# A change to a kernel

A Trainium2 kernel in raw Bass. Each change is traced through the code before it is run; then its result is given, and at the end why.

## The inputs

From the reference program:

~~~python
D_MODEL = 1024
BATCH = 1
SEQ = 512
DEPTH = 1
N_BRANCH = 4
MIX = D_MODEL // 4
ML_HEADS = 4
ML_DH = MIX // ML_HEADS
ML_CHUNK = 64
GLA_HEADS = 4
GLA_DH = MIX // GLA_HEADS
GLA_RANK = 16
GLA_TAU = 16.0
GLA_CHUNK = 16
CONF_WIDTH = 31
SC_WIDTH = 3
FFN_WIDTH = 3
FFN_HIDDEN = ((8 * D_MODEL // 3 + 255) // 256) * 256
EPS = 1e-6
IN_SPLITS = (
    ("ml_q", MIX), ("ml_k", MIX), ("ml_v", MIX), ("ml_o", MIX),
    ("ml_i", ML_HEADS), ("ml_f", ML_HEADS),
    ("gla_q", MIX), ("gla_k", MIX), ("gla_v", MIX), ("gla_r", MIX), ("gla_a", GLA_RANK),
    ("conf", 2 * MIX),
    ("sc", 3 * MIX),
    ("gate", N_BRANCH * D_MODEL),
)
IN_WIDTH = sum(w for _, w in IN_SPLITS)
POOL_WIDTH = D_MODEL // 2
POOL_GROUPS = 4
POOL_GROUP_DIM = POOL_WIDTH // POOL_GROUPS
POOL_WINDOWS = (2, 4, 8, 16)
N_HEADS = 8
HEAD_DIM = 64
ATTN_WIDTH = N_HEADS * HEAD_DIM
ROT_DIM = HEAD_DIM // 4
ROPE_THETA = 500000.0
IDX_HEADS = 8
IDX_DIM = 64
TOPK_MAX = 256
Q_BLOCK = 128
def setup_inputs(seed=0):
    out = dict(first_inputs(seed))
    for name, value in second_inputs(seed + 1).items():
        if name != "x":
            out[name + "_2"] = value
    return out
def setup_inputs(seed=0):
    import zlib
    import numpy as np
    out = dict(_drawn_inputs(seed))
    spreads = {}
    factors = {'tm_post_g': 3.066,
     'cm_post_g': 3.112,
     'ml_i_bias': 64.0,
     'ml_norm_g': 7.443,
     'gla_a_bias': 6.866,
     'gla_norm_g': 6.089,
     'conf_dw_b': 8.0,
     'conf_ln_g': 6.412,
     'conf_ln_b': 34.152,
     'conf_out_b': 25.09,
     'merge_gate_b': 8.0,
     'conv_b_2': 4.422,
     'norm_mix_g_2': 2.955,
     'norm_ffn_g_2': 3.384}
    for name, (base, spread) in spreads.items():
        noise = np.random.default_rng([zlib.crc32(name.encode()), seed]).standard_normal(out[name].shape)
        drawn = base * np.exp(spread * noise) if base else spread * noise
        out[name] = __import__('jax').numpy.asarray(drawn.astype(out[name].dtype))
    for name, factor in factors.items():
        out[name] = (out[name] * factor).astype(out[name].dtype)
    return out
~~~

## The kernel

This version passes the check below. Parts that the changes do not touch are left out, as marked.

~~~python
import numpy as np
import concourse.bass as bass
from concourse import mybir
from contextlib import ExitStack
FP32 = mybir.dt.float32
F32R = mybir.dt.float32r
U32 = mybir.dt.uint32
ALU = mybir.AluOpType
ACT = mybir.ActivationFunctionType
AX = mybir.AxisListType
P = 128
D = 1024
# ... lines 13 to 17 left out
HD = 64
# ... lines 19 to 32 left out
ADA_SUMMED = 6
# ... lines 34 to 54 left out
CONSTS = [("ident", P), ("ones_d", P), ("ones_head", P), ("ones_mix", P), ("causal_st", P), ("causal_qk", P),
# ... lines 56 to 64 left out
def shape_constants():
# ... lines 66 to 72 left out
    put("ones_d", np.full((P, P), 1.0 / D))
# ... lines 74 to 95 left out
        self.bank, self.n, self.full = bank, n, None
# ... lines 97 to 118 left out
def program(nc, A, out):
    ctx = ExitStack()
    with ctx:
# ... lines 122 to 124 left out
        def sem(name):
            if name not in sems:
                sems[name] = ctx.enter_context(nc.semaphore(name))
            return sems[name]
# ... lines 129 to 148 left out
        bank = [ctx.enter_context(nc.psum_tensor(f"bank{b}", [P, 512], FP32)) for b in range(8)]
# ... lines 150 to 158 left out
        def const(name):
            at, n = CONST_AT[name]
            return cst[:, at:at + n]
# ... lines 162 to 164 left out
        ident = const("ident")
# ... lines 166 to 170 left out
        R = 2 * KT * S
# ... lines 172 to 219 left out
        x_sq, x1_sq, y1_rows = area(R, KT, S), area(0, KT, S), area(KT * S, TT, D)
        rows_of = lambda name: y1_rows if name == "wo" else y_rows
# ... lines 222 to 229 left out
        hi_done = sem("w_hi_done")
# ... lines 231 to 255 left out
        U, unit = {}, 0
        for name, n in [("sc", 3), ("conf", 2), ("ifa", 1), ("ml", 4), ("gate3", 4), ("y3", 1), ("gla", 4),
                        ("gate2", 4), ("y2", 1), ("gate0", 4), ("y0", 1), ("gate1", 4), ("y1", 1),
                        ("wo", 4), ("up1", FT), ("down1", FT // 2),
# ... lines 260 to 279 left out
        HALF = S // 2
        OUT_ORDER = [(d, 4 * b + c) for b in range(2) for d in (2, 3) for c in range(4)]
        TURN_BEHIND, MEAN_BEHIND = (2, 5), (3, 5)
        def half_of(b):
            return slice(b * HALF, (b + 1) * HALF)
        tiles, T = Tiles(), {}
# ... lines 286 to 328 left out
        for b in (7, 6, 5, 4, 0, 1, 2, 3):
            take("wo", (b,))
        for b in (7, 6, 5, 4):
            take("res1", (b,))
        take("ss2", HOLD)
        for b in (6, 0, 1, 6):
            take("res1", (b,))
        take("ss2", HOLD)
        for b in (5, 4, 2, 3):
            take("up1", (b,), 1, FT // 2)
# ... lines 339 to 369 left out
        for name, per, step in [(n, 2, 1) for n in ("sc", "conf", "ml", "gla", "gate0", "gate1", "gate2", "gate3", "q", "k",
                                                    "v", "iq", "gp", "ga", "wo2")] + \
                [("up1", 2, 2), ("up2", 2, 2), ("ifa", 1, 1), ("ikw", 1, 1), ("yp", 4, 1), ("ya", 4, 1)] + \
# ... lines 373 to 377 left out
        T["wo"][KT - 1].full = (w_used, U["wo"] + 4, 0)
        for m in range(2):
            T["pool"][2 + m].full = (w_used, U["pool"] + m + 1, 0)
        for k, t in enumerate(T["ss2"] + T["ss4"] + T["ss5"]):
# ... lines 382 to 391 left out
        def _(sp):
# ... lines 393 to 452 left out
            for k in range(4):
                row_unit(U["wo"] + k, A["w_o"][0], k * 2 * P)
            ffn_units("1", A["ffn_w_up"][0], A["ffn_w_down"][0])
            def rows_between(name, X, gather):
                for half in range(2):
                    for hh in range(2):
                        rows = X[hh * HD + half * 8:hh * HD + half * 8 + 8]
                        at = half * HD + hh * 32
                        if name == "ik":
                            if gather:
                                dst, src = turned[name][at:at + 32, :], rows.unsqueeze(1).broadcast_to([8, 4, S])
                            else:
                                dst, src = rows, turned[name][at:at + 32:4, :]
                        else:
                            dst, src = (turned[name][at:at + 32, :], rows) if gather else (rows, turned[name][at:at + 32, :])
                        sp.dma_start(dst, src).then_inc(sem(f"{name}_{'out' if gather else 'back'}"), 16)
            def rotary_out(name, X, last):
                wait_read(sp, last)
# ... lines 471 to 509 left out
        def _(pool):
# ... lines 511 to 523 left out
            def lo(u):
                pool.wait_ge(hi_done, u + 1)
                pool.tensor_tensor(w_lo[u % 2][:, :], raw[u % 2][:, :], w_hi[u % 2][:, :].bitcast(FP32), ALU.subtract)\
                    .then_inc(parted[u % 2], 1)
# ... lines 528 to 535 left out
            for n in range(MT * TT):
# ... lines 537 to 539 left out
                for hh in range(2):
                    h = 2 * t + hh
                    pool.tensor_tensor(tbuf[:, hh, :].rearrange("p (c d) -> p c d", c=CPT),
                                       gl_v[:, j, h * HD:(h + 1) * HD].unsqueeze(1).broadcast_to([P, CPT, HD]),
                                       const("chunk_of").unsqueeze(2).broadcast_to([P, CPT, HD]), ALU.mult)\
                        .then_inc(sem("gl_placed"), 1)
            lo(U["y2"])
            lo(U["wo"] + 2)
# ... lines 548 to 558 left out
            def conv1_done(k, part, i):
                wait_read(pool, T["up1"][2 * k + part], i)
# ... lines 561 to 587 left out
        def _(act):
# ... lines 589 to 786 left out
            log_and_exp()
            gla_squares(1)
            rsqrt(T["gl_ms"][1])
            split(U["y2"] + 1)
            act.wait_ge(w_used, U["y2"] + 1)
            for k in range(2):
                y_split(gl_k[:, k, :], 2 + k, 5 + k)
            def ada_more(b, c):
                for n in ADA_LOADED.get((b, c), ()):
                    if n >= 12:
                        act.wait_ge(sem("ada_turned"), n - 3)
                    ada_load(act, n)
            for b, used in ((0, "y2"), (1, "y0")):
                for c in range(4):
                    gate_step(f"gate{b}", c, b * KT, U[f"gate{b}"] + c, used)
                    ada_more(b, c)
                split(U[f"y{b}"] + 1)
                ada_more(b, 4)
            def merged_hi(n, cs=range(KT)):
                for c in cs:
                    act.wait_ge(sem("added"), KT * n + c + 1)
                    act.activation(h_hi[:, c, :], merged[:, c, :], ACT.Copy).then_inc(sem("h_hi"), 1)
            def summed_square(n, src):
                return act.activation(squared[:, n, :], src, ACT.Square)
            log_and_exp()
            merged_hi(2, range(4))
            y_sums, y_factor = fin_s[:, 0:2 * TT], fin_s[:, 2 * TT:3 * TT]
            def row_square(name, n):
                t = T[name][n]
                wait_full(act, t)
                act.activation(sq[:, n % 2, :], bank[t.bank][:, :], ACT.Square, accum_out=y_sums[:, n:n + 1]).then_inc(sem(f"{name}_sq"), 1)
            def row_factor(name, tt):
                r = y_factor[:, tt:tt + 1]
                act.wait_ge(sem(f"{name}_summed"), tt + 1)
                ch.link(act.activation(r, r, ACT.Ln, scale=1.0 / D, bias=eps))
                act.activation(r, r, ACT.Exp, scale=-0.5).then_inc(sem(f"{name}_rms"), 1)
            def row_scaled(name, tt):
                t = T[name][2 * tt]
                act.wait_ge(sem(f"{name}_rms"), tt + 1)
                release(act.activation(rows_of(name)[:, tt, 0:S], bank[t.bank][:, :], ACT.Copy, scale=y_factor[:, tt:tt + 1]), t)
            def rows(name, tt):
                row_square(name, 2 * tt)
                row_square(name, 2 * tt + 1)
                row_factor(name, tt)
            def x1_square(b, cs):
                for c in cs:
                    act.wait_ge(sem("x_ready"), KT + KT * b + c + 2)
                    act.activation(x1_sq[:, c:c + 2, half_of(b)], x[:, c:c + 2, half_of(b)], ACT.Square).then_inc(sem("x1_sq"), 1)
            def half_rsqrt(b):
                t, tok = T["ss2"][b], half_of(b)
                wait_full(act, t)
                ch.link(act.activation(rstd[:, tok], bank[t.bank][:, 0:HALF], ACT.Ln, bias=eps))
                release(act.activation(rstd[:, tok], rstd[:, tok], ACT.Exp, scale=-0.5), t)
            def ffn_hi(b, cs):
                for c in cs:
                    hn[0] += 1
                    act.wait_ge(sem("h_t"), hn[0])
                    act.activation(h_hi[:, c, half_of(b)], h_t[:, c % 4, :], ACT.Identity, bias=mod[:, 3 * KT + c:3 * KT + c + 1])\
                       .then_inc(sem("h_hi"), 1)
            def ffn_hi_pair(b, c):
                hn[0] += 2
                act.wait_ge(sem("h_t"), hn[0])
                for n in (c, c + 1):
                    kw = dict(scale=gain[:, 2, n:n + 1], bias=mod[:, 3 * KT + n:3 * KT + n + 1])
                    act.activation(h_32[:, n % 4, :], h_t[:, n % 4, :], ACT.Identity, **kw)
                    act.activation(h_hi[:, n, half_of(b)], h_t[:, n % 4, :], ACT.Identity, **kw).then_inc(sem("h_hi"), 1)
            split(U["wo"] + 1)
            merged_hi(2, range(4, KT))
            for k in (1, 2):
                split(U["wo"] + k + 1)
            rows("wo", 0)
            rows("wo", 1)
            row_scaled("wo", 1)
            act.wait_ge(w_used, U["y1"] + 1)
            act.wait_ge(loaded[1], loaded_at(U["up1"] + 1))
            act.activation(y_hi[:, :, :].rearrange("p a b -> p (a b)"), raw[1][:, :], ACT.Copy).then_inc(sem("ahead_hi"), 1)
            x1_square(0, (0, 2, 4, 6))
# ... lines 864 to 871 stand in the diff
            row_factor("wo", 3)
            ffn_hi(0, (2,))
            row_scaled("wo", 2)
            ffn_hi(0, (3,))
            row_scaled("wo", 3)
            for c in (4, 6):
                ffn_hi_pair(0, c)
# ... lines 879 to 887 stand in the diff
                def part_hi(d, i=0):
                    act.wait_ge(sem("hid" + n), 2 * d + 3 + i * 2)
                    if d >= 2:
                        act.wait_ge(w_used, down + d - 1 + i)
                    k = 2 * (d % 2)
                    act.activation(y_hi[:, k:k + 2, :].rearrange("p a b -> p (a b)"), work[:, bass.ds(i * (2 * S) + d * 2 * S, 2 * S)],
                                   ACT.Copy).then_inc(sem("down_hi" + n), 1)
                def up_units(i, last=False, begun=False):
                    if begun:
                        split(up + 2)
                    for k in range(2):
                        if not begun:
                            split(up + k + 1, i * 2, 2)
                        if last:
                            part_hi(k)
                        act.wait_ge(sem("hid" + n), i * 2 + 1)
                        for part in range(2):
                            t = T["up" + n][2 * k + part]
                            if deferred:
                                wait_read(act, t, i)
                                src = scaled[:, k, part, :]
                            else:
                                wait_full(act, t, i)
                                src = bank[t.bank][:, :]
                            at = COLUMN[taps[2]] + part * FT + k
                            kw = {}
                            if bias:
                                kw["bias"] = par[:, bass.ds(i * 2 + (COLUMN[bias] + part * FT + k), 1)]
                            act.activation(cbuf[:, k, part, :], src, ACT.Identity,
                                           scale=par[:, bass.ds(i * 2 + at, 1)], **kw).then_inc(sem("center" + n), 1)
                        if deferred:
                            act.wait_ge(sem("conv2"), i * 4 + (2 * k + 1))
                        else:
                            wait_read(act, T["up" + n][2 * k], i)
                        act.activation(cbuf[:, k, 0, :], cbuf[:, k, 0, :], ACT.Silu).then_inc(sem("silu" + n), 1)
                up_units(0, begun=True)
                with act.Fori(1, FT // 2 - 1) as i:
                    up_units(i)
                up_units(FT // 2 - 1, last=True)
                split(down + 1)
                split(down + 2)
                part_hi(2)
                with act.Fori(0, 4) as i:
                    for d in (2, 3):
                        split(down + d + 1, i * 2, 2)
                        part_hi(d + 1, i * 2)
                if down + FT // 2 < N_UNITS:
                    split(down + FT // 2)
            ffn("1", ("ffn_dw_w/0", "ffn_dw_w/1", "ffn_dw_w/2"), None)
            log_and_exp()
            def mixed_hi(b, cs):
                for c in cs:
                    act.wait_ge(sem("x_ready"), 3 * KT + KT * b + c + 1)
                    act.activation(h_hi[:, c, half_of(b)], x[:, c, half_of(b)], ACT.Identity, scale=col("norm_mix_g_2", c))\
                       .then_inc(sem("h_hi"), 1)
            def x_square(b, cs):
                for c in cs:
                    act.activation(x_sq[:, c:c + 2, half_of(b)], x[:, c:c + 2, half_of(b)], ACT.Square).then_inc(sem("x_sq"), 1)
            for tt in range(TT - 1):
                rows("down1", tt)
            row_square("down1", 2 * TT - 2)
            mixed_hi(0, (0, 1, 2))
            row_square("down1", 2 * TT - 1)
            mixed_hi(0, (3,))
            row_factor("down1", TT - 1)
            row_scaled("down1", TT - 1)
            mixed_hi(0, (4,))
            split(U["pool"] + 1)
            mixed_hi(0, (5,))
            x_square(0, (0, 2))
            mixed_hi(0, (6, 7))
            x_square(0, (4, 6))
            for c in range(0, KT, 2):
                mixed_hi(1, (c, c + 1))
                x_square(1, (c,))
# ... lines 963 to 1105 left out
        def _(pe):
            def weights_ready(u, i=0):
                pe.wait_ge(parted[u % 2], u // 2 + 1 + i)
            def three(dst, u, at, n, hi, lo, first, last, onto=False):
# ... lines 1110 to 1112 left out
                return pe.matmul(dst, w_lo[s][:, at:at + n], hi, start=False, stop=last, skip_group_check=onto)
            def three_of(dst, w_h, w_l, at, n, hi, lo, first, last, onto=False):
# ... lines 1115 to 1118 left out
                return pe.matmul(dst, w_l, hi, start=False, stop=last, skip_group_check=onto)
            def three_v(dst, u, at, n, hi, lo, first, last, onto=False):
# ... lines 1121 to 1123 left out
                return pe.matmul(dst, hi, w_lo[s][:, at:at + n], start=False, stop=last, skip_group_check=onto)
# ... lines 1125 to 1133 left out
            def column_unit(u, tl, kt=KT, hi=h_hi, lo=h_lo, j=0, rows=P, fresh=False, at=0):
                weights_ready(u, j)
                C = UNIT // kt
                for n, t in enumerate(tl):
                    wait_free(pe, t, j)
                    for k in range(kt):
                        if fresh and n == 0:
                            pe.wait_ge(sem("h_ready"), hseen[0] + k + 1)
                        mm = three(bank[t.bank][0:rows, :], u, k * C + (at + n) * P, rows, hi[:, k, :], lo[:, k, :], k == 0, k == kt - 1)
# ... lines 1143 to 1145 left out
            def fresh_units(u, tl, ks, first):
                for k in ks:
# ... lines 1148 to 1188 left out
            def mean_of_sum(t, parts, there=()):
                wait_free(pe, t)
                for n, src in enumerate(parts):
                    if there:
                        pe.wait_ge(*there[n])
                    mm = pe.matmul(bank[t.bank][:, :], const("ones_d"), src, start=n == 0, stop=n == len(parts) - 1)
# ... lines 1195 to 1234 left out
            done(pe.matmul(bank[t.bank][:, :], const("ones_d"), tbuf[:, 0, :], start=True, stop=True), t)
# ... lines 1236 to 1260 left out
            def conformer_mean(t, src, there):
                wait_free(pe, t)
                for c in range(MT):
                    pe.wait_ge(there, c + 1)
                    mm = pe.matmul(bank[t.bank][:, :], const("ones_mix"), src[:, c, :], start=c == 0, stop=c == MT - 1)
# ... lines 1266 to 1269 left out
            def ml_spread(h):
                t = T["ml_d"][h]
                wait_free(pe, t)
                done(pe.matmul(bank[t.bank][:, :], const("sel")[0:MH, h * P:(h + 1) * P], ml_nm[0:MH, :], start=True, stop=True), t)
# ... lines 1274 to 1339 left out
            def gla_scores(n):
                c, hh = divmod(n, 2)
                rows, t = slice(hh * HD, (hh + 1) * HD), T["gl_a"][n]
                wait_free(pe, t)
                pe.wait_ge(sem("gl_ks"), c + 1)
                for j in range(TT):
                    mm = pe.matmul(bank[t.bank][:, j * P:(j + 1) * P], gl_k[rows, c, j * P:(j + 1) * P],
                                   gl_q[rows, c, j * P:(j + 1) * P], start=True, stop=True)
                done(mm, t)
            def gla_within(n):
                c, hh = divmod(n, 2)
                rows, o = slice(hh * HD, (hh + 1) * HD), T["gl_o"][c]
                wait_read(pe, T["gl_a"][n])
                for j in range(TT):
                    mm = pe.matmul(bank[o.bank][rows, j * P:(j + 1) * P], gl_v[:, j, n * HD:(n + 1) * HD], gl_at[:, j, :],
                                   start=j == 0, stop=False, skip_group_check=True)
                mm.then_inc(sem("gl_at_used"), 1)
            def gla_before(c):
                o = T["gl_o"][c]
                pe.wait_ge(sem("gl_state"), c + 1)
                for k in range(1, NC):
                    for hh in range(2):
                        rows = slice(hh * HD, (hh + 1) * HD)
                        mm = pe.matmul(bank[o.bank][rows, k * GC:(k + 1) * GC], gl_u[rows, :, k - 1], gl_q[rows, c, k * GC:(k + 1) * GC],
                                       start=False, stop=k == NC - 1, skip_group_check=True)
                return mm
            def gla_result(c, tile):
                gla_scores(2 * c)
                gla_scores(2 * c + 1)
                column_part("gate2", tile, 0, 4)
                wait_free(pe, T["gl_o"][c])
                gla_within(2 * c)
                column_part("gate2", tile, 4, KT)
                gla_within(2 * c + 1)
                done(gla_before(c), T["gl_o"][c])
            def gla_mean_square(c):
                wait_read(pe, T["gl_o"][c])
                t = T["gl_ms"][c]
                wait_free(pe, t)
                done(pe.matmul(bank[t.bank][:, :], const("ones_head"), gl_sq, start=True, stop=True), t)
            for c in range(MT):
                wait_read(pe, T["gl_kdT"][c])
            for n in range(TT):
                gla_states(n)
            gla_result(0, 4)
            gla_states(TT)
            gla_mean_square(0)
            for n in range(TT + 1, 2 * TT):
                gla_states(n)
            gla_result(1, 7)
            gla_mean_square(1)
            branch_unit("y2", 2, 4)
            for k in range(2):
                for c in range(4):
                    column_unit(U[f"gate{k}"] + c, T[f"gate{k}"][2 * c:2 * c + 2])
                    for p in ADA_TURNED.get((k, c), ()):
                        ada_columns(T["ada1"][0], p, 8)
                branch_unit(f"y{k}", 2 * k, 6 + 2 * k)
                for p in ADA_TURNED[(k, 4)]:
                    ada_columns(T["ada1"][0], p, 8)
            def out_part(d, c):
                u, t = U["wo"] + d, T["wo"][c]
                tt, half = divmod(c, 2)
                if d == 0:
                    wait_free(pe, t)
                for q in range(2):
                    k = 2 * d + q
                    pe.wait_ge(sem("h_ready"), hseen[0] + k + 1)
                    mm = three_v(bank[t.bank][:, :], u, q * D + half * S, S, h_hi[:, k, tt * P:(tt + 1) * P], h_lo[:, k, tt * P:(tt + 1) * P],
                                 k == 0, k == KT - 1)
                if d == 3:
                    done(mm, t)
                return mm
            def rows_turned(name, res, b, ns=range(4)):
                for i in ns:
                    if i == ns[0]:
                        for n in range(4 * b, 4 * b + 4):
                            wait_read(pe, T[name][n])
                    t = T[res][4 * b + i]
                    wait_free(pe, t)
                    for c in (2 * i, 2 * i + 1):
                        for m in range(2):
                            at = (c % 2) * HALF + m * P
# ... lines 1423 to 1433 stand in the diff
                for c in range(KT):
                    mm = out_part(d, c)
                mm.then_inc(w_used, 1)
            weights_ready(U["wo"] + 2)
            for d, c in OUT_ORDER:
                if (d, c) == (3, 0):
                    weights_ready(U["wo"] + 3)
                mm = out_part(d, c)
                if (d, c) == (2, KT - 1):
                    mm.then_inc(w_used, 1)
                if (d, c) == TURN_BEHIND:
                    rows_turned("wo", "res1", 0)
                if (d, c) == MEAN_BEHIND:
                    half_mean(0)
            hseen[0] += KT
            def ffn(n, behind=None):
                up, down = U["up" + n], U["down" + n]
                def up_part(b, m, ks):
                    weights_ready(up + m)
                    for k in ks:
                        pe.wait_ge(sem("h_ready"), hseen[0] + KT * b + k + 1)
                        for part in range(2):
                            t = T["up1"][2 * m + part]
                            if b == 0 and k == 0:
                                wait_free(pe, t)
                            hi, lo = (y_hi, y_lo) if m else (w_hi[up % 2], w_lo[up % 2])
                            mm = three_of(bank[t.bank][:, half_of(b)], hi, lo, k * 256 + part * P, P, h_hi[:, k, half_of(b)], h_lo[:, k, half_of(b)],
                                          b == 0 and k == 0, b == 1 and k == KT - 1, True)
                            if b == 1 and k == KT - 1:
                                done(mm, t)
                if n == "1":
                    up_part(0, 0, range(4))
                    rows_turned("wo", "res1", 1)
                    up_part(0, 1, range(4))
                    up_part(0, 0, range(4, KT))
                    up_part(0, 1, range(4, 6))
                    half_mean(1)
                    for p in range(20, 24):
                        ada_columns(T["ada2"][0], p, 20)
                    up_part(0, 1, range(6, KT))
                    for m in range(2):
                        up_part(1, m, range(KT))
                    hseen[0] += 2 * KT
                else:
                    fresh_unit(up, T["up2"][0:2])
                    pe.wait_ge(sem("sq_added"), 6)
                    pe.wait_ge(sem("x5_sq"), 8)
                    mean_of_sum(T["ss5"][0], (acc, squared[:, KT - 1, :]))
                    column_unit(up + 1, T["up2"][2:4])
                with pe.Fori(1, FT // 2) as i:
                    for k in range(2):
                        column_unit(up + k, T["up" + n][2 * k:2 * k + 2], j=i)
                def down_unit(d, i=0, first=False, last=False, behind=None):
                    u = down + d
                    weights_ready(u, i)
                    pe.wait_ge(sem("down_lo" + n), d + 1 + i * 2)
                    onto = n == "2"
                    if first and onto:
                        pe.wait_ge(sem("x_ready"), 6 * KT)
                    for c, t in enumerate(T["down" + n]):
                        tt, half = divmod(c, 2)
                        tok = slice(tt * P, (tt + 1) * P)
                        if first:
                            wait_free(pe, t)
                        if first and onto:
                            for m in range(4):
                                pe.matmul(bank[t.bank][:, m * P:(m + 1) * P], x[:, 4 * half + m, tok], ident, start=m == 0, stop=False,
                                          is_transpose=True, skip_group_check=True)
                        for q in range(2):
                            k = 2 * (d % 2) + q
                            mm = three_v(bank[t.bank][:, :], u, q * D + half * S, S, y_hi[:, k, tok], y_lo[:, k, tok],
                                         first and q == 0 and not onto, last and q == 1, onto)
                        if last:
                            done(mm, t)
                        if behind:
                            behind(c)
                    if not last:
# ... lines 1511 to 1516 left out
                down_unit(10, last=True, behind=behind)
# ... lines 1518 to 1521 left out
            def pool_part(b, k, m):
# ... lines 1523 to 1526 left out
                for n in range(2):
                    mm = three(bank[t.bank][:, half_of(n)], u, k * 256 + n * P, P, h_hi[:, k, half_of(b)], h_lo[:, k, half_of(b)],
# ... lines 1529 to 1542 left out
            for ks in (range(4), range(4, KT)):
                for m in range(2):
                    for k in ks:
# ... lines 1546 to 1551 left out
            for tt in range(TT):
                mm = pe.matmul(bank[t.bank][:, tt:tt + 1], x_sq[:, 0, tt * P:(tt + 1) * P], const("ones_d")[:, 0:1], start=True, stop=True)
# ... lines 1554 to 1572 left out
            column_unit(U["ikw"], T["ikw"], rows=P)
# ... lines 1574 to 1667 left out
        def _(dve):
            ch = Chain(dve, "dve_step")
            def lo(u, i=0):
                dve.wait_ge(hi_done, u + 1 + i)
                dve.tensor_tensor(w_lo[u % 2][:, :], raw[u % 2][:, :], w_hi[u % 2][:, :].bitcast(FP32), ALU.subtract)\
                   .then_inc(parted[u % 2], 1)
# ... lines 1674 to 1699 left out
            def ada_sum(n, unit):
# ... lines 1701 to 1703 left out
                last = ADA_SUMMED if n < 4 else KT
                ch.link(dve.tensor_scalar(unit[:, 0, :], unit[:, 0, :], c_act[:, 0:1], None, ALU.mult))
                for k in range(1, last):
                    ins = dve.scalar_tensor_tensor(out=unit[:, 0, :], in0=unit[:, k, :], scalar=c_act[:, k:k + 1], in1=unit[:, 0, :],
                                                   op0=ALU.mult, op1=ALU.add)
                    if k < last - 1:
# ... lines 1710 to 1838 left out
            def ml_mask(h):
# ... lines 1840 to 1843 left out
                dve.tensor_tensor(ml_masked[:, h % 2, :].rearrange("p (j t) -> p j t", j=TT), bank[t.bank][:, :].rearrange("p (j t) -> p j t", j=TT),
                                  const("causal_st").unsqueeze(1).broadcast_to([P, TT, P]), ALU.add).then_inc(sem("ml_masked"), 1)
# ... lines 1846 to 1910 left out
            def gated(name, bias=None, first=False, last=False, low_at=None):
                for c in range(KT):
# ... lines 1913 to 1928 left out
                    if last and c >= 2:
# ... lines 1930 to 1935 left out
            for c in range(MT):
# ... lines 1937 to 1941 left out
                ch.link(dve.tensor_tensor_scan(gl_bs[:, c, :], const("chunk_reset"), gl_bs[:, c, :], 0.0, ALU.mult, ALU.add))
# ... lines 1943 to 1983 left out
            for c in range(MT):
# ... lines 1985 to 1994 left out
                for j in range(TT):
                    wait_read(dve, T["gl_u"][c * TT + j])
                flat = lambda a: a.rearrange("p e k -> p (e k)")
                dve.tensor_tensor_scan(flat(gl_u[:, :, :]), flat(gl_ab[:, :, :]), flat(gl_u[:, :, :]), 0.0, ALU.mult, ALU.add)\
                   .then_inc(sem("gl_state"), 1)
                if c:
                    gla_norm(0)
                for hh in range(2):
                    n = 2 * c + hh
                    if n == 1:
                        lo(U["gate2"] + 3)
                    t = T["gl_a"][n]
                    wait_full(dve, t)
                    if n:
                        dve.wait_ge(sem("gl_at_used"), n)
                    release(dve.copy_predicated(gl_at[:, :, :], const("block_causal").bitcast(U32).unsqueeze(1).broadcast_to([P, TT, P]),
                                                bank[t.bank][:, :].rearrange("p (a b) -> p a b", a=TT)), t)
            gla_norm(1)
            gated("y2", "conf_out_b", low_at=U["gate0"])
            for k in range(2):
                y_lo_of(gl_k[:, k, :], 2 + k, 7 + k)
            def sums(*parts):
                for n in parts:
                    ada_sum(n, ada_place(n))
            lo(U["gate0"] + 1)
            sums(8, 9)
            lo(U["gate0"] + 2)
            sums(10, 11)
            lo(U["gate0"] + 3)
            sums(12, 13)
            lo(U["y0"])
            gated("y0", low_at=U["gate1"])
            lo(U["gate1"] + 1)
            sums(14, 15)
            lo(U["gate1"] + 2)
            sums(16, 17)
            lo(U["gate1"] + 3)
            sums(18, 19)
            lo(U["y1"])
            sums(20, 21)
            ada_out(T["ada1"][0], 2 * KT, 3 * KT)
            wait_read(dve, T["ada1"][0])
            ch.tick(dve.tensor_tensor(gain[:, 1, :], mod[:, 2 * KT:3 * KT], col("tm_post_g", 0, KT), ALU.mult))
            ch.tick(dve.scalar_tensor_tensor(out=gain[:, 2, :], in0=mod[:, 4 * KT:5 * KT], scalar=1.0, in1=col("cm_pre_g", 0, KT),
                                             op0=ALU.add, op1=ALU.mult))
            dve.wait_ge(ch.sem, ch.n)
            gated("y1", last=True, low_at=U["wo"])
            lo(U["wo"] + 1)
            for c in (KT - 2, KT - 1):
                merged_low(c)
            sums(22, 23)
            lo(U["wo"] + 3)
            an = [0]
            def add_square(n):
                if n > 1:
                    dve.wait_ge(sem("sq_added"), an[0])
                dve.tensor_tensor(acc, squared[:, 0, :] if n == 1 else acc, squared[:, n, :], ALU.add).then_inc(sem("sq_added"), 1)
                an[0] += 1
            y_sums, y_factor = fin_s[:, 0:2 * TT], fin_s[:, 2 * TT:3 * TT]
            def row_sum(name, tt):
                dve.wait_ge(sem(f"{name}_sq"), 2 * tt + 2)
                dve.tensor_tensor(y_factor[:, tt:tt + 1], y_sums[:, 2 * tt:2 * tt + 1], y_sums[:, 2 * tt + 1:2 * tt + 2], ALU.add)\
                   .then_inc(sem(f"{name}_summed"), 1)
            def row_scaled(name, tt, halves=(0, 1)):
                dve.wait_ge(sem(f"{name}_rms"), tt + 1)
                for half in halves:
                    t = T[name][2 * tt + half]
                    release(dve.tensor_scalar(rows_of(name)[:, tt, half * S:(half + 1) * S], bank[t.bank][:, :], y_factor[:, tt:tt + 1], None, ALU.mult), t)
            def x_gained(res, k, b, c):
                i, m = divmod(c, 2)
                t = T[res][4 * b + i]
                wait_full(dve, t)
                dve.scalar_tensor_tensor(out=x[:, c, half_of(b)], in0=bank[t.bank][:, m * HALF:(m + 1) * HALF], scalar=gain[:, k, c:c + 1],
                                         in1=x[:, c, half_of(b)], op0=ALU.mult, op1=ALU.add).then_inc(sem("x_ready"), 1)
                if m:
# ... lines 2070 to 2081 stand in the diff
                dve.scalar_tensor_tensor(out=h_t[:, c % 4, :], in0=x[:, c, half_of(b)], scalar=gain[:, 2, c:c + 1], in1=rstd[:, half_of(b)],
                                         op0=ALU.mult, op1=ALU.mult).then_inc(sem("h_t"), 1)
            def ffn_pair(b, c):
                dve.wait_ge(sem("h_ready"), hn[0])
                dve.tensor_tensor(h_t[:, c % 4:c % 4 + 2, :], x[:, c:c + 2, half_of(b)], rstd[:, half_of(b)].unsqueeze(1).broadcast_to([P, 2, HALF]),
                                  ALU.mult).then_inc(sem("h_t"), 2)
            def ffn_pair_lo(b, c):
                hn[0] += 2
                dve.wait_ge(sem("h_hi"), hn[0])
                dve.tensor_tensor(h_lo[:, c:c + 2, half_of(b)], h_32[:, c % 4:c % 4 + 2, :], h_hi[:, c:c + 2, half_of(b)].bitcast(FP32),
                                  ALU.subtract).then_inc(sem("h_ready"), 2)
            def ffn_lo(b, c):
                hn[0] += 1
                dve.wait_ge(sem("h_hi"), hn[0])
                dve.scalar_tensor_tensor(out=h_lo[:, c, half_of(b)], in0=h_t[:, c % 4, :], scalar=mod[:, 3 * KT + c:3 * KT + c + 1],
                                         in1=h_hi[:, c, half_of(b)].bitcast(FP32), op0=ALU.add, op1=ALU.subtract).then_inc(sem("h_ready"), 1)
            for tt in range(2):
                row_sum("wo", tt)
                row_scaled("wo", tt, (0, 1) if tt == 0 else (1,))
# ... lines 2101 to 2108 stand in the diff
            ffn_lo(0, 0)
            row_sum("wo", 3)
            ffn_t(0, 2)
            ffn_lo(0, 1)
            ffn_t(0, 3)
            ffn_lo(0, 2)
            row_scaled("wo", 2, (1,))
            ffn_lo(0, 3)
            row_scaled("wo", 3, (1,))
            for c in (4, 6):
                ffn_pair(0, c)
                for n in range(c - 4, c - 2):
                    x_gained("res1", 1, 1, n)
# ... lines 2122 to 2137 stand in the diff
                deferred = n == "2"
                def part_lo(d, i=0):
                    dve.wait_ge(sem("down_hi" + n), d + 1 + i)
                    k = 2 * (d % 2)
                    flat = lambda a: a[:, k:k + 2, :].rearrange("p a b -> p (a b)")
                    dve.tensor_tensor(flat(y_lo), work[:, bass.ds(i * (2 * S) + d * 2 * S, 2 * S)], flat(y_hi).bitcast(FP32),
                                      ALU.subtract).then_inc(sem("down_lo" + n), 1)
                def up_units(i, last=False, begun=False):
                    if begun:
                        lo(up + 2)
                    for k in range(2):
                        if not begun:
                            lo(up + k + 1, i * 2)
                        if last:
                            part_lo(k)
                        if deferred:
                            for part in range(2):
                                t = T["up2"][2 * k + part]
                                wait_full(dve, t, i)
                                release(dve.tensor_tensor(scaled[:, k, part, :], bank[t.bank][:, :], rstd[:, :], ALU.mult), t)
                        for tap in (1, 0):
                            for part in range(2):
                                t, c = T["up" + n][2 * k + part], cbuf[:, k, part, :]
                                src = scaled[:, k, part, :] if deferred else bank[t.bank][:, :]
                                if tap:
                                    dve.wait_ge(sem("center" + n), i * 4 + (2 * k + part + 1))
                                else:
                                    dve.wait_ge(sem("tap" + n), i * 4 + (2 * k + part + 1))
                                w = par[:, bass.ds(i * 2 + (COLUMN[taps[tap]] + part * FT + k), 1)]
                                back = 2 - tap
                                ins = dve.scalar_tensor_tensor(out=c[:, back:S], in0=src[:, 0:S - back], scalar=w,
                                                               in1=c[:, back:S], op0=ALU.mult, op1=ALU.add)
                                if tap:
                                    ins.then_inc(sem("tap" + n), 1)
                                elif deferred:
                                    ins.then_inc(sem("conv2"), 1)
                                else:
                                    release(ins, t)
                up_units(0, begun=True)
                if n == "1":
                    ada_out(T["ada2"][0], 5 * KT, KT)
                    wait_read(dve, T["ada2"][0])
                    ch.link(dve.tensor_tensor(gain[:, 3, :], mod[:, 5 * KT:6 * KT], col("cm_post_g", 0, KT), ALU.mult))
                with dve.Fori(1, FT // 2 - 1) as i:
                    up_units(i)
                up_units(FT // 2 - 1, last=True)
                lo(down + 1)
                lo(down + 2)
                part_lo(2)
                with dve.Fori(0, 4) as i:
                    for d in (2, 3):
                        lo(down + d + 1, i * 2)
                        part_lo(d + 1, i * 2)
                if down + FT // 2 < N_UNITS:
                    lo(down + FT // 2)
            ffn("1", ("ffn_dw_w/0", "ffn_dw_w/1"))
            def low_part(c, gains, tok=slice(0, S)):
                hn[0] += 1
                dve.wait_ge(sem("h_hi"), hn[0])
                dve.scalar_tensor_tensor(out=h_lo[:, c, tok], in0=x[:, c, tok], scalar=gains[:, c:c + 1], in1=h_hi[:, c, tok].bitcast(FP32),
                                         op0=ALU.mult, op1=ALU.subtract).then_inc(sem("h_ready"), 1)
            def mixed_low(b, c):
                low_part(c, col("norm_mix_g_2", 0, KT), half_of(b))
            for tt in range(TT - 1):
                row_sum("down1", tt)
                row_scaled("down1", tt)
            x_gained("res", 3, 0, 0)
            x_gained("res", 3, 0, 1)
            mixed_low(0, 0)
            x_gained("res", 3, 0, 2)
            mixed_low(0, 1)
            x_gained("res", 3, 0, 3)
            mixed_low(0, 2)
            row_sum("down1", TT - 1)
            mixed_low(0, 3)
# ... lines 2213 to 2234 left out
            for m in range(2):
                for b in range(2):
                    t = T["pool"][2 * b + m]
                    wait_full(dve, t)
                    release(dve.tensor_tensor(pooled[:, 2 * m:2 * m + 2, 16 + b * HALF:16 + (b + 1) * HALF],
                                              bank[t.bank][:, :].rearrange("p (a b) -> p a b", a=2),
                                              rstd[:, half_of(b)].unsqueeze(1).broadcast_to([P, 2, HALF]), ALU.mult), t)
            for t in T["pool"]:
                wait_read(dve, t)
            def window_mean(g):
# ... lines 2245 to 2250 left out
                pc = const("pool_count")[:, g * 16:(g + 1) * 16]
# ... lines 2252 to 2274 left out
            def rotate(name):
                r, sin = turned[name], const("rope_sin")
# ... lines 2277 to 2279 left out
                ch.link(dve.tensor_tensor(r, r, const("rope_cos"), ALU.mult))
                ch.link(dve.tensor_tensor(r, r, turn_part, ALU.add))
                dve.nop().then_inc(sem(f"{name}_turned"), 1)
            def index_sum(p):
# ... lines 2284 to 2296 left out
                if h0 + 2 == NH2:
                    ch.link(dve.tensor_tensor(acc[:, qt * P:N], acc[:, qt * P:N], const("causal_qk"), ALU.add))
# ... lines 2299 to 2309 left out
            ch.link(dve.tensor_copy(masks[0], const("causal_qk")))
# ... lines 2311 to 2488 left out
~~~

## The check

Each version is built for the chip and then run in the instruction-level simulator with its race detector on. The run must end, and the outputs must be finite and agree with the reference within bounds. A version can fail by a data race, a semaphore race, a deadlock, NaN or inf, wrong values, a read of memory that it has not written, or a refusal by the build. The simulator fills memory that was never written with NaN and refuses most reads of bytes that still belong to an earlier tile.

## Change 1, to the kernel above

~~~diff
--- before.py
+++ after.py
@@ -864,8 +864,8 @@
             split(U["up1"])
             act.nop().then_inc(hi_done, 1)
             rows("wo", 2)
+            half_rsqrt(0)
             row_square("wo", 6)
-            half_rsqrt(0)
             ffn_hi(0, (0,))
             row_square("wo", 7)
             ffn_hi(0, (1,))
@@ -879,9 +879,9 @@
                 x1_square(1, (c - 4,))
             x1_square(1, (4, 6))
             half_rsqrt(1)
-            ffn_hi(1, (0, 1))
-            for c in (2, 4, 6):
-                ffn_hi_pair(1, c)
+            for c in (0, 4):
+                ffn_hi(1, (c, c + 1))
+                ffn_hi_pair(1, c + 2)
             def ffn(n, taps, bias):
                 up, down = U["up" + n], U["down" + n]
                 deferred = n == "2"
@@ -1423,11 +1423,13 @@
                             mm = pe.transpose(bank[t.bank][:, at:at + P], rows_of(name)[:, 2 * b + m, c * P:(c + 1) * P], ident)
                     done(mm, t)
             def half_mean(b):
-                t = T["ss2"][b]
+                t, ks = T["ss2"][b], (range(2), (0, 1, 4, 5, 6, 7))[b]
                 pe.wait_ge(sem("x1_sum"), b + 1)
                 wait_free(pe, t)
-                for k in range(2):
-                    mm = pe.matmul(bank[t.bank][:, 0:HALF], const("ones_d"), x1_sq[:, k, half_of(b)], start=k == 0, stop=k == 1)
+                for k in ks:
+                    if k >= 2:
+                        pe.wait_ge(sem("x1_sq"), 4 * b + k // 2 + 1)
+                    mm = pe.matmul(bank[t.bank][:, 0:HALF], const("ones_d"), x1_sq[:, k, half_of(b)], start=k == 0, stop=k == ks[-1])
                 mm.then_inc(sem("ss_done"), 1)
             for d in range(2):
                 weights_ready(U["wo"] + d)
@@ -2070,12 +2072,13 @@
                     dve.wait_ge(sem("x_ready"), k * KT + KT * b + c + 1)
                     dve.nop().then_inc(read[t.bank], 1)
             def x1_sum(b):
-                for k in range(1, 4):
+                last = (3, 1)[b]
+                for k in range(1, last + 1):
                     dve.wait_ge(sem("x1_sq"), 4 * b + k + 1)
                     if k > 1:
-                        dve.wait_ge(sem("x1_added"), 2 * b + k - 1)
+                        dve.wait_ge(sem("x1_added"), k - 1)
                     ins = dve.tensor_tensor(x1_sq[:, 0:2, half_of(b)], x1_sq[:, 0:2, half_of(b)], x1_sq[:, 2 * k:2 * k + 2, half_of(b)], ALU.add)
-                    ins.then_inc(sem("x1_added" if k < 3 else "x1_sum"), 1)
+                    ins.then_inc(sem("x1_added" if k < last else "x1_sum"), 1)
             def ffn_t(b, c):
                 if b or c >= 4:
                     dve.wait_ge(sem("h_ready"), hn[0])
@@ -2101,8 +2104,8 @@
             for c in range(KT):
                 x_gained("res1", 1, 0, c)
             x1_sum(0)
+            lo(U["up1"])
             row_sum("wo", 2)
-            lo(U["up1"])
             wait_read(dve, T["ss2"][0])
             ffn_t(0, 0)
             ffn_t(0, 1)
@@ -2122,16 +2125,20 @@
                 ffn_pair_lo(0, c)
             for c in range(4, KT):
                 x_gained("res1", 1, 1, c)
-            x1_sum(1)
+                if c == 5:
+                    x1_sum(1)
             wait_read(dve, T["ss2"][1])
             ffn_t(1, 0)
             ffn_t(1, 1)
             ffn_lo(1, 0)
             ffn_pair(1, 2)
             ffn_lo(1, 1)
-            for c in (4, 6):
-                ffn_pair(1, c)
-                ffn_pair_lo(1, c - 2)
+            ffn_t(1, 4)
+            ffn_pair_lo(1, 2)
+            ffn_t(1, 5)
+            ffn_lo(1, 4)
+            ffn_pair(1, 6)
+            ffn_lo(1, 5)
             ffn_pair_lo(1, 6)
             def ffn(n, taps):
                 up, down = U["up" + n], U["down" + n]
~~~

### Trace

1. Hunks in order.
   - ACT: `half_rsqrt(0)` moves ahead of `row_square("wo", 6)`. It touches `rstd` half 0, the bank of `ss2[0]` and the ACT chain.
   - ACT: half 1 becomes `ffn_hi` 0,1; pair 2,3; `ffn_hi` 4,5; pair 6,7. It touches `h_t`, `h_32`, `h_hi` and the semaphores `h_t` and `h_hi`.
   - PE: `half_mean(1)` sums six columns of `x1_sq` and gains waits on `x1_sq`.
   - DVE: `x1_sum(1)` does one add instead of three; the `x1_added` wait is renumbered.
   - DVE: `lo(U["up1"])` goes ahead of `row_sum("wo", 2)`.
   - DVE: `x1_sum(1)` moves to just after `c == 5`, and the half-1 sequence is rewritten to match ACT.

2. Can `half_rsqrt(0)` wait on something that needs `row_square("wo", 6)`? `OUT_ORDER` runs d=2 and d=3 for c 0..3, then d=2 c 4..7, then d=3 c 4..7. `half_mean(0)` is issued after (3,5), while `wo[6]` is finished by (3,6). So `ss2[0]` does not depend on `wo[6]` or its square. `half_mean(0)` waits `x1_sum` 1 and a free bank; both come from the DVE's half-0 `x_gained` and `x1_sum(0)`, which stand before the moved lines. `rows("wo", 2)`, ahead of `half_rsqrt(0)`, uses `wo[4]` and `wo[5]`, complete by (3,5). No cycle appears here.

3. Does `lo(U["up1"])` before `row_sum("wo", 2)` make a cycle? ACT runs `split(U["up1"])`, the nop, then `rows("wo", 2)`, whose `row_factor` waits `wo_summed` 3.
   The DVE's `lo` waits `hi_done` at up1+1, which precedes that wait in ACT order.
   up1 is wo+4, the same parity as wo+2. The body of `split` is left out, but `w_used` for wo+2 is raised at (2,7), before (3,4), and no later DVE line is needed to reach it: `rows_turned("wo", "res1", 0)` at (2,5) needs reads of `wo` 0..3, done earlier.
   After `lo`, the DVE does `row_sum`, which waits `wo_sq` 6 from `row_square` 4 and 5, then ACT proceeds to `half_rsqrt(0)` and the DVE's `wait_read` on `ss2[0]` is met. The `w_lo` write keeps the same wait on `hi_done` that it had.

4. `half_mean(0)` and `x1_sum(0)`: `ks` is `range(2)`, so start is at 0 and stop at 1, with no new waits. `x1_sum(0)` has `last` 3: waits on `x1_sq` of 2, 3, 4; the k=2 add waits `x1_added` 1 and k=3 waits 2. Increments of `x1_added` come at k=1 and k=2, and `x1_sum` reaches 1 at k=3. The counts agree.

5. `x1_sum(1)`: `last` 1, so k=1 only, waiting `x1_sq` 4+1+1 = 6. ACT's `x1_square(0, ...)` gave 4; `x1_square(1, (0,))` gives 5 and `(2,)` gives 6. Columns 2:4 are added into 0:2, and `x1_sum` becomes 2. `x1_added` stays at 2, and no printed wait asks for more.
   Does every column enter the mean? PE sums 0, 1 (holding 0+2 and 1+3), 4, 5, 6, 7. All eight are covered once, scaled by `ones_d`, start at k=0, stop at `ks[-1]` = 7. The order of fp32 addition changes, but not the sum beyond rounding.

6. Are the new PE reads ordered after their writes? k=4 and 5 wait 4+2+1 = 7; k=6 and 7 wait 4+3+1 = 8. ACT's `x1_square(1, (4, 6))` raises exactly 7 after columns 4,5 and 8 after columns 6,7. Only ACT raises `x1_sq` in the printed code, and the Trainium skill's PSUM page says ScalarE's queue is strict FIFO. Columns 0 and 1 are covered by `x1_sum` 2.
   The group is alone in its bank until stop: the waits fall inside it, yet PE issues nothing else meanwhile. Other open groups belong to `up1`, on banks 5, 4, 2, 3. The value of `HOLD` is left out; `wait_free` still guards the bank.

7. Does the early `x1_sum(1)` deadlock? It needs `x1_sq` 6, whose ACT write waits `x_ready` 8+8+2+2 = 20, that is `x_gained` half 1 c=3, done inside the DVE's `for c in (4, 6)` loop. ACT reaches that square after `ffn_hi_pair(0, 6)`, whose `ffn_pair(0, 6)` is also earlier on the DVE. Columns 4,5 need `x_ready` 22 (c=5, before `x1_sum(1)`), and 6,7 need 24 (c=7, right after). PE waiting in `half_mean(1)` blocks none of these: `rows_turned("wo", "res1", 1)` has already been issued. It completes.

8. What may overwrite `x1_sq` columns 4..7 of half 1 while PE still reads them? Formerly the DVE read them. `half_rsqrt(1)` waits `ss2[1]` full, signalled on the last matmul through `ss_done`; the DVE's half-1 h work waits for that, and the second half of `up1`, hence all of the FFN's hidden output, lies behind it. The Trainium skill's TensorE page says matmuls complete in program order, so one increment on the last covers the six. Some Pool and SP lines are left out; the printed ones show no earlier overwrite.

9. Half-1 rings by hand, with B each semaphore's own base count. `h_t` has four slots, c%4.
   - `ffn_t` 0 and 1 wait `h_ready` B and raise `h_t` to B+2. ACT's hi 0,1 raise `h_hi` to B+2.
   - `ffn_lo` 0 waits `h_hi` B+1 and gives `h_ready` B+1. `ffn_pair` 2 waits B+1 and raises `h_t` to B+4. `ffn_lo` 1 gives B+2.
   - `ffn_t` 4 waits `h_ready` B+2 and rewrites slot 0. Its old readers, hi 0 and lo 0, are done by B+1. `h_t` is B+5.
   - `ffn_pair_lo` 2 waits `h_hi` B+4, after ACT's pair 2,3, giving `h_ready` B+4.
   - `ffn_t` 5 waits B+4 and rewrites slot 1, whose readers ended by B+2. `h_t` is B+6.
   - `ffn_lo` 4 waits `h_hi` B+5, after ACT's `ffn_hi` 4, which waited `h_t` B+5. `h_ready` is B+5.
   - `ffn_pair` 6 waits B+5 and rewrites slots 2,3, read only by ACT's pair 2,3, finished by `h_hi` B+4. `h_t` is B+8.
   - `ffn_lo` 5 and `ffn_pair_lo` 6 end at `h_ready` B+8.

10. Could ACT's pair 6 overwrite `h_32` slots 2,3 before `ffn_pair_lo` 2 has read them? ACT waits `h_t` B+8, raised by `ffn_pair` 6, which waited `h_ready` B+5, beyond the B+4 that `ffn_pair_lo` 2 raised. Ordered.
    PE's `h_ready` waits count columns in the order 0..7, and the DVE raises them in that order.

11. Do columns 4 and 5 keep their values in the new form? `ffn_t` multiplies x by `gain[:, 2, c]` and `rstd`; `ffn_hi` adds `mod` 3*KT+c without a scale; `ffn_lo` adds the same shift and subtracts `h_hi`. The pair form applied the gain on ACT instead. They agree mathematically, and gain and shift are not both applied twice.

12. Weighing: no cycle, miscount or lost column was found. The riskiest new access is PE's read of `x1_sq` columns 4..7 of half 1, closed on the write side by `pe.wait_ge(sem("x1_sq"), 4 * b + k // 2 + 1)`. What remains is the left-out Pool and SP code that might reuse that area. The forecast is that the version passes.

Verdict before the run: it passes the check (chance of passing: 92 in 100).

### Result

The version failed with a semaphore race.

~~~text
SemaphoreRace: DVE (I-9406) waits for semaphore $102 w_hi_done >= 39, which can be met by Activation (I-1270) (incremented it to 39) and also by Activation (I-1271) (incremented it to 40): on hardware the wait may pass after either.
~~~

## Trying a fix

Counting `U` gives `wo` = 34 and `up1` = 38, so the DVE's wait is the one in `lo(U["up1"])`, at 38 + 1 = 39. Activation's increment to 39 is likely that of `split(U["up1"])`, whose body is left out; the one to 40 is the `act.nop()` after it. A sequencer nop does not wait for an earlier engine instruction to complete, so it may count first and open the wait while `w_hi` is unfinished. Formerly `row_sum("wo", 2)` waited `wo_sq` 6 first, raised by squares behind both increments. Moving `lo` ahead removed that cover. Step 3 checked only that `hi_done` arrives. The repair can order the nop after the counted increment. An Activation wait before the nop does this at the source and keeps the DVE's early `lo`. No other printed nop raises `hi_done`.

~~~diff
--- before.py
+++ after.py
@@ -863,4 +863,5 @@
             x1_square(0, (0, 2, 4, 6))
             split(U["up1"])
+            act.wait_ge(hi_done, U["up1"] + 1)
             act.nop().then_inc(hi_done, 1)
             rows("wo", 2)
~~~

Activation now waits for 39 before its nop gives 40, so the uncounted increment is ordered after the one that the DVE's wait counts. The added wait depends only on Activation's own earlier work, so it adds no cycle, and no semaphore count changes. The `x1_sq`, `h_t`, `h_hi` and `h_ready` counts recount correctly. The remaining risk is a fault hidden behind this one, mainly in the new `x1_sq` reads or in left-out code. Chance of passing: 88 in 100.

The patched version passed the check.

The run confirms that ordering the nop behind the counted increment removes the message; the patched version was not run on a chip. The patch cures the fault and keeps every line of the change. It gives up Activation's freedom to go on to the nop and `rows("wo", 2)` before the split is complete. Moving `lo(U["up1"])` back behind `row_sum("wo", 2)` would also mend it, at the cost of that hunk. The try rests on the body of `split`, which is left out: that the increment to 39 is its own is inferred from the count and from the order of the printed lines. No hunk was tested alone.

## Why change 1 failed

A wait for at least a count tolerates an uncounted increment that is ordered after the wait, or after the increments that the wait counted. Here the nop's increment was ordered after neither.

A chip would likely be harmed (not run). By the Trainium skill's PSUM page, the sequencer waits only for earlier instructions to be dispatched, so `lo` could read an unfinished `w_hi`.

The trace in hindsight. Step 3 went wrong. It closed with "The `w_lo` write keeps the same wait on `hi_done` that it had." The wait's text was unchanged, but what ordered it was not. The step quoted "ACT runs `split(U["up1"])`, the nop, then `rows("wo", 2)`" and looked for a cycle. It never asked what the nop increments.

The printed line `act.nop().then_inc(hi_done, 1)` raises the very semaphore that `dve.wait_ge(hi_done, u + 1 + i)` waits on. Listing the raises of `hi_done` near the moved wait would have shown this one, with nothing on ACT between it and the split that waits for the split's completion or for the DVE. The patched version supplies the first of these.

The counts in steps 4 to 10 stand on recount. Step 12's "no cycle, miscount or lost column" left out this kind of fault, and step 12 named the wrong access as riskiest.

To carry over. When a wait is moved ahead of another wait on the same engine, list the increments of its semaphore and check that each one it does not count is ordered after the wait, or after the increments that it counts, or is still covered, together with the increments that it counts, by a wait that stays ahead of it. Look first where one sits on a nop that follows an engine instruction.
